# A change to a kernel

A Trainium2 kernel in Tile. Each change is traced through the code before it is run; then its result is given, and at the end why.

## The inputs

From the reference program:

~~~python
D_MODEL = 1024
BATCH = 1
SEQ = 512
DEPTH = 2
GRID_W = 64
CTX_LEN = 256
N_MOD = 6
FFN_HIDDEN = -(-8 * D_MODEL // (3 * 256)) * 256
NORM_EPS = 1e-6
FOURIER_WIDTH = D_MODEL // 2
FOURIER_GROUPS = 4
FOURIER_GROUP_DIM = FOURIER_WIDTH // FOURIER_GROUPS
SSD_HEAD_DIM = 64
SSD_INNER = 3 * D_MODEL // 2
SSD_HEADS = SSD_INNER // SSD_HEAD_DIM
SSD_GROUPS = 4
SSD_HEADS_PER_GROUP = SSD_HEADS // SSD_GROUPS
SSD_STATE = 128
SSD_CONV = 5
SSD_CHUNK = 128
SSD_XBC = SSD_INNER + 2 * SSD_GROUPS * SSD_STATE
DT_MIN = 0.001
DT_MAX = 0.1
EVEN_IN = FOURIER_WIDTH + SSD_INNER + SSD_XBC + 2 * SSD_HEADS
EVEN_SPLIT = [FOURIER_WIDTH, FOURIER_WIDTH + SSD_INNER, FOURIER_WIDTH + SSD_INNER + SSD_XBC]
EVEN_OUT = FOURIER_WIDTH + SSD_INNER
ATTN_HEADS = D_MODEL // 128
ATTN_QK_DIM = 64
ATTN_V_DIM = 2 * ATTN_QK_DIM
QK_WIDTH = ATTN_HEADS * 2 * ATTN_QK_DIM
ATTN_WIDTH = ATTN_HEADS * ATTN_V_DIM
ATTN_SCALE = ATTN_QK_DIM ** -0.5
Q_BLOCK = 128
ROPE_BASE = 10000.0
~~~

The reference program's inputs, by name, type and shape:

~~~text
x: float32 [1, 512, 1024]
c: float32 [1, 1024]
ctx: float32 [1, 256, 1024]
c_ctx: float32 [1024]
mod_w: float32 [2, 1024, 6144]
mod_b: float32 [2, 6144]
norm_g: float32 [2, 4, 1024]
ffn_w_gate: float32 [2, 1024, 2816]
ffn_w_up: float32 [2, 1024, 2816]
ffn_w_down: float32 [2, 2816, 1024]
ev_w_in: float32 [1, 1024, 4656]
ev_conv_w: float32 [1, 5, 2560]
ev_conv_b: float32 [1, 2560]
ev_dt_bias: float32 [1, 2, 24]
ev_a_log: float32 [1, 2, 24]
ev_d_skip: float32 [1, 2, 24]
ev_gnorm_g: float32 [1, 1536]
ev_w_out: float32 [1, 2048, 1024]
od_w_in: float32 [1, 1024, 4096]
od_lambda: float32 [1, 4, 64]
od_subln_g: float32 [1, 128]
od_conv_w: float32 [1, 31, 512]
od_conv_b: float32 [1, 512]
od_cnorm_g: float32 [1, 512]
od_cnorm_b: float32 [1, 512]
od_w_out: float32 [1, 1536, 1024]
~~~

## The kernel

This version passes the check below. Parts that the changes do not touch are left out, as marked.

~~~python
import math
from contextlib import ExitStack
import concourse.bass as bass
import concourse.tile as tile
from concourse import mybir
from concourse._compat import with_exitstack
F32 = mybir.dt.float32
F32R = mybir.dt.float32r
I32 = mybir.dt.int32
AF = mybir.ActivationFunctionType
ALU = mybir.AluOpType
AX = mybir.AxisListType
# ... lines 13 to 15 left out
SEQ = 512
CTX = 256
T = SEQ + CTX
KT = 8
NH = 22
EPS = 1e-6
GW = 384
# ... lines 23 to 48 left out
def backbone_kernel(ctx, tc, xt, vec, dtrow, dskip, lam, w_mod, w_gate, w_up, w_down, w_in0, w_out0, w_in1, w_out1,
                    consts, dft_c, dft_l, rope, out):
    nc = tc.nc
    def pool(es, name, bufs=1, space=None, side=None):
        kw = {}
        if space is not None:
            kw["space"] = space
        if space is not DRAM:
            kw["reuse_waits"] = "tile"
        if side is not None:
            kw["side"] = side
        return es.enter_context(tc.tile_pool(name=name, bufs=bufs, **kw))
    dram = pool(ctx, "dram", 1, DRAM)
    cst = pool(ctx, "cst")
    big = pool(ctx, "big")
# ... lines 64 to 81 left out
    def split(raw, hi, lo, eng=None):
        nc.scalar.copy(hi, raw)
        (eng or nc.vector).tensor_tensor(out=lo, in0=raw, in1=f32(hi), op=SUB)
    class Weights:
        def __init__(self, es, raw, n, pool_every=0, haste=0):
            self.haste = haste
            self.p = pool(es, "wp", side="right")
            self.raw_bufs, self.n, self.every, self.count = raw, n, pool_every, 0
        def raw(self, src, n=1024):
            r = self.p.tile([128, 1024], F32, tag="raw", name="raw", bufs=self.raw_bufs)
            self.last = nc.sync.dma_start(out=r[:, 0:n], in_=src).ins
            return r
        def unit(self, src):
            r = self.r = self.raw(src)
            w = self.p.tile([128, 2, 1024], F32R, tag="w", name="w", bufs=self.n)
            hi, lo = w[:, 0], w[:, 1]
            self.count += 1
            with tc.high_priority(offset=self.haste):
                split(r, hi, lo, nc.gpsimd if self.every and self.count % self.every == 0 else None)
            return hi, lo
    def mm3(parts, lhs, rhs, start, stop):
        (lh, ll), (rh, rl) = lhs, rhs
        for i, (a, b) in enumerate(((lh, rh), (lh, rl), (ll, rh))):
            for dst, sl in parts:
                nc.tensor.matmul(dst, a, b[:, sl], start=(start and i == 0), stop=(stop and i == 2))
    LAT, CTXS, ALL = slice(0, SEQ), slice(SEQ, T), slice(0, T)
    BLK = [slice(0, 256), slice(256, 512), slice(512, 768)]
    def parts(ps, nt=T):
        r = [(ps[:, LAT], LAT)]
        if nt == T:
            r.append((ps[:, CTXS], CTXS))
        return r
    def proj(dst, unit, xh, xl):
        hi, lo = unit
        hi = hi.rearrange("p (k m) -> p k m", k=KT)
        lo = lo.rearrange("p (k m) -> p k m", k=KT)
        for k in range(KT):
            mm3(dst, (hi[:, k, :], lo[:, k, :]), (xh[:, k, :], xl[:, k, :]), k == 0, k == KT - 1)
    def proj_blocks(ps, unit, xh, xl, nt):
        for b in BLK[:nt // 256]:
            proj([(ps[:, b], b)], unit, xh, xl)
    mod = cst.tile([128, 2, 2, 6, KT], F32, name="mod")
    silc = cst.tile([128, KT, 2], F32, name="silc")
    gate_g = cst.tile([128, 2, 2, 2, KT], F32, name="gate_g")
    in_g = cst.tile([128, 2, 2, 2, KT], F32, name="in_g")
    nc.scalar.activation(silc, vcol(V_C, 16).rearrange("p (k w) -> p k w", w=2), AF.Silu)
    def mod_done(l, w, j):
        if j in (1, 4):
            n = 0 if j == 1 else 2
            nc.vector.scalar_tensor_tensor(out=in_g[:, l, w, j // 3, :], in0=mod[:, l, w, j, :], scalar=1.0,
                                           in1=vcol(V_NORMG + l * 32 + n * 8, 8), op0=ADD, op1=MUL)
        if j in (2, 5):
# ... lines 134 to 147 stand in the diff
                if w == 0 and k == 0:
                    nc.vector.tensor_scalar(out=acc, in0=raw, scalar1=s, scalar2=None, op0=MUL)
                elif w == 0:
                    nc.vector.scalar_tensor_tensor(out=acc, in0=raw, scalar=s, in1=acc, op0=MUL, op1=ADD)
                elif k == 0:
                    nc.scalar.activation(acc, raw, AF.Identity, scale=s)
                else:
                    nc.scalar.activation(raw, raw, AF.Identity, scale=s)
                    nc.gpsimd.tensor_tensor(out=acc, in0=acc, in1=raw, op=ADD)
# ... lines 157 to 163 stand in the diff
            reds.append(red)
        yield
        yield
        for w, red in enumerate(reds):
            ps = psum1()
            nc.tensor.matmul(ps[:, 0:32], sel, red, start=True, stop=True)
            pk = modp.tile([128, KT, 4], F32, tag="mpk", name="mpk", bufs=2)
            nc.vector.tensor_tensor(out=pk, in0=ps[:, 0:32].rearrange("p (k q) -> p k q", q=4),
                                    in1=qmask.unsqueeze(1).to_broadcast([128, KT, 4]), op=MUL)
            m1 = modp.tile([128, KT], F32, tag="mm1", name="mm1", bufs=2)
            nc.vector.tensor_reduce(out=m1, in_=pk, axis=AX.X, op=ADD)
            nc.vector.tensor_tensor(out=mod[:, l, w, j, :], in0=m1, in1=vcol(V_MODB + l * 48 + j * 8, 8), op=ADD)
            mod_done(l, w, j)
        yield
    def chain(*gens):
        for g in gens:
            yield from g
    def step(gen, n=1):
        for _ in range(n):
            if next(gen, "end") == "end":
                return
    def step_after(gen, n, after):
        with ExitStack() as st:
            for i in after:
                st.enter_context(tc.issue_after(i))
            step(gen, n)
    def drain(gen):
        for _ in gen:
# ... lines 192 to 195 left out
    def rsqrt(y, src, count):
        n = src.shape[-1]
# ... lines 198 to 200 left out
        nc.vector.tensor_scalar(out=v, in0=src, scalar1=1.0 / count, scalar2=EPS, op0=MUL, op1=ADD)
# ... lines 202 to 212 left out
        ps = psum1()
# ... lines 214 to 232 left out
    def squares(src, sq=None):
        if sq is None:
            sq = nrm[0].tile([128, 6, 384], F32, tag="sq", name="sq", bufs=nrm[2])
            sq = sq.rearrange("p a b -> p (a b)")[:, 0:2048].rearrange("p (k t) -> p k t", k=KT)
        nc.scalar.activation(sq, src, AF.Square)
# ... lines 238 to 242 left out
    def both(f):
        f(nc.vector, 0, KV)
        f(nc.gpsimd, KV, KT)
    def scale_rows(t, src, r):
        both(lambda e, a, b: e.tensor_tensor(out=t[:, a:b], in0=src[:, a:b], in1=bk(r, b - a), op=MUL))
# ... lines 248 to 255 left out
    def affine2(t, xh, xl):
        act = nc.scalar.copy(xh[:, 0:4], t[:, 0:4])
        nc.vector.tensor_tensor(out=xl[:, 0:4], in0=t[:, 0:4], in1=f32(xh[:, 0:4]), op=SUB)
        nc.vector.tensor_copy(xh[:, 4:8], t[:, 4:8])
        dve = nc.vector.tensor_tensor(out=xl[:, 4:6], in0=t[:, 4:6], in1=f32(xh[:, 4:6]), op=SUB)
        pool_ = nc.gpsimd.tensor_tensor(out=xl[:, 6:8], in0=t[:, 6:8], in1=f32(xh[:, 6:8]), op=SUB)
        turned[:] = [dve.ins, act.ins, pool_.ins]
    def affine(t, l, w, half, xh, xl):
        affine1(t, l, w, half)
        affine2(t, xh, xl)
    def gate(t, src, g):
        nc.gpsimd.tensor_tensor(out=t[:, KV:KT], in0=src[:, KV:KT],
                                in1=g[:, KV:KT].unsqueeze(2).to_broadcast([128, KT - KV, 256]), op=MUL)
    def scale_both(t, src, g, r):
        for k in range(KV):
            nc.vector.scalar_tensor_tensor(out=t[:, k], in0=src[:, k], scalar=g[:, k:k + 1], in1=r, op0=MUL, op1=MUL)
        nc.gpsimd.tensor_tensor(out=t[:, KV:KT], in0=t[:, KV:KT], in1=bk(r, KT - KV), op=MUL)
    def shift_split(t, m, xh, xl):
        for k in range(KT):
            c = m[:, k:k + 1]
            if k in (2, 5):
                nc.vector.tensor_scalar(out=xh[:, k], in0=t[:, k], scalar1=c, scalar2=None, op0=ADD)
            else:
                act = nc.scalar.activation(xh[:, k], t[:, k], AF.Identity, bias=c)
            dve = nc.vector.scalar_tensor_tensor(out=xl[:, k], in0=t[:, k], scalar=c, in1=f32(xh[:, k]), op0=ADD,
                                                 op1=SUB)
        turned[:] = [dve.ins, act.ins]
# ... lines 283 to 287 left out
    class Turn:
        def __init__(self, o, h, l, half, xh, xl, nl=None, nhalf=None):
            self.o, self.h, self.l, self.half, self.xh, self.xl, self.nl, self.nhalf = o, h, l, half, xh, xl, nl, nhalf
        @hasty
        def r1(self, b):
# ... lines 293 to 295 left out
            gate(o, o, gate_g[:, self.l, b.start // SEQ, self.half])
        @hasty
        def r2(self, b, psum1):
            o, h = self.o[:, :, b], self.h[:, :, b]
            r = rstd(psum1, self.sq[b.start][:, 0:2], 1024)
            scale_both(o, o, gate_g[:, self.l, b.start // SEQ, self.half], r)
            both(lambda e, a, c: e.tensor_tensor(out=h[:, a:c], in0=h[:, a:c], in1=o[:, a:c], op=ADD))
        @hasty
        def q2(self, b):
            squares(self.h[:, :, b], self.o[:, :, b])
            gate(self.o[:, :, b], self.h[:, :, b], in_g[:, self.nl, b.start // SEQ, self.nhalf])
        @hasty
        def p1(self, b, psum1):
            o, h = self.o[:, :, b], self.h[:, :, b]
            scale_both(o, h, in_g[:, self.nl, b.start // SEQ, self.nhalf], rstd(psum1, o[:, 0:2], 1024))
        @hasty
        def p2(self, b, psum1=None):
            if psum1 is not None:
                self.p1(b, psum1)
            self.ready = getattr(self, "ready", []) + [b]
            shift_split(self.o[:, :, b], mod[:, self.nl, b.start // SEQ, 3 * self.nhalf], self.xh[:, :, b],
                        self.xl[:, :, b])
        def whole(self):
            for b in sorted(self.ready, key=lambda b: b.start == 256):
                nc.gpsimd.tensor_tensor(out=self.o[:, :, b], in0=f32(self.xh[:, :, b]), in1=f32(self.xl[:, :, b]),
                                        op=ADD)
            return self.o
# ... lines 323 to 332 left out
    def accumulate(psf, acc, units, ys, first, sls, ms=range(KT)):
        for m in ms:
            ps = psf()
            for i, (u, y) in enumerate(zip(units, ys)):
                mm3([(ps[:, s], s) for s in sls], (u[0][:, m * 128:(m + 1) * 128], u[1][:, m * 128:(m + 1) * 128]),
                    y, i == 0, i == len(units) - 1)
            s = slice(sls[0].start, sls[-1].stop)
            if first:
                nc.scalar.copy(acc[:, m, s], ps[:, s])
            else:
                nc.vector.tensor_tensor(out=acc[:, m, s], in0=acc[:, m, s], in1=ps[:, s], op=ADD)
    def accumulate1(psf, acc, units, ys, first, sls, ms=range(KT)):
        for m in ms:
            for s in sls:
                ps = psf()[:, 0:s.stop - s.start]
                for i, (u, y) in enumerate(zip(units, ys)):
                    mm3([(ps, s)], (u[0][:, m * 128:(m + 1) * 128], u[1][:, m * 128:(m + 1) * 128]),
                        y, i == 0, i == len(units) - 1)
                if first:
                    nc.scalar.copy(acc[:, m, s], ps)
                else:
                    nc.vector.tensor_tensor(out=acc[:, m, s], in0=acc[:, m, s], in1=ps, op=ADD)
    xh0 = big.tile([128, KT, T], F32R, tag="S0", name="xh0")
    xl0 = big.tile([128, KT, T], F32R, tag="S1", name="xl0")
# ... lines 357 to 372 left out
    with ExitStack() as es:
        tp = pool(es, "dtp")
        fp = pool(es, "fp")
        psp = pool(es, "ps", 1, PSUM)
        wts = Weights(es, 4, 4, 0, 0)
        modp = pool(es, "modp")
# ... lines 379 to 382 left out
        def psmm(i=None):
            if i is None:
# ... lines 385 to 392 left out
        def norm_x(b):
# ... lines 394 to 396 left out
            halves = [ps[:, 512:768], ps[:, 0:512]]
            st = rstd_stages(lambda: halves.pop(0), sq[:, 0:2], 1024)
# ... lines 399 to 404 left out
        def scaled(b):
            g = in_g[:, 0, b.start // SEQ, 0]
            for h in range(2):
                ks = slice(4 * h, 4 * h + 4)
# ... lines 409 to 416 left out
        def shifted(b):
            m = mod[:, 0, b.start // SEQ, 0]
# ... lines 419 to 426 left out
        def head_unit(k):
            hu.append(wts.unit(w_in0[k]))
            hraw.append(wts.r)
        def mod_raw(j, k):
            tag = ("mraw", "mraw", "mraw", "macc0", "macc1")[k % 5]
            raw = modp.tile([128, 1024], F32, tag=tag, name="mraw", bufs=3 if k % 5 < 3 else 1)
            return raw, nc.sync.dma_start(out=raw, in_=w_mod[0, j, k]).ins
        def mod_sum(mps, raw, k):
            for n in range(2):
                nc.tensor.matmul(mps[n][0:2, :], silc[:, k, :], raw[:, n * 512:(n + 1) * 512],
                                 start=(k == 0), stop=(k == KT - 1))
        def mod_turn(mps, j):
            mrow = np_.tile([2, 1024], F32, tag="mrow", name="mrow", bufs=1)
            mt = psmm(2)[:, 0:16].rearrange("p (k w) -> p k w", w=2)
            for i in range(2):
                (nc.vector.tensor_copy, nc.scalar.copy)[i](mrow[:, i * 512:(i + 1) * 512], mps[i][0:2, :])
                for q in range(4):
                    b = i * 4 + q
                    turn = nc.tensor.transpose(mt[:, b, :], mrow[:, b * 128:(b + 1) * 128], ident[0:2, 0:2]).ins
# ... lines 446 to 452 left out
        for k in range(KT):
            raw, lead = mod_raw(1, k)
            mod_sum(mps, raw, k)
# ... lines 456 to 460 left out
        es.enter_context(tc.issue_after(lead))
# ... lines 462 to 464 left out
        hps = [psmm() for _ in hu]
        scaled(BLK[0])
        mps = [psum1() for i in range(2)]
        raws = [mod_raw(0, k)[0] for k in range(KT)]
# ... lines 469 to 502 left out
        after = list(turned)
        modgen = chain(*[mod_vec(modp, psum1, 0, j, True, 3) for j in (2,)])
        rows = tp.tile([128, 2, 48], F32, name="rows")
# ... lines 506 to 508 left out
        def dt_stage():
            def t288(name, tag=None):
                return tp.tile([128, 6, 48], F32, tag=tag or name, name=name)
            dr = tp.tile([48, T], F32, tag="at", name="dr")
# ... lines 513 to 556 left out
            at = tp.tile([48, T], F32, tag="at", name="at")
# ... lines 558 to 569 left out
        def f_split(ps, head=None):
# ... lines 571 to 636 left out
    with ExitStack() as es:
        sp = pool(es, "ssd")
        psp = pool(es, "ps", 1, PSUM)
        wts = Weights(es, 3, 4, 3, 300)
# ... lines 641 to 644 left out
            return psp.tile([128, 512], F32, tag="mm", name="ps_mm", bufs=4)
        def psum1():
            return psp.tile([128, 512], F32, tag="s", name="ps_s", bufs=2)
        def z_block(b):
            us = []
            def item(c):
                if c == 0:
                    for i in range(2):
                        u = wts.unit(w_in0[UI_Z + 2 * b + i])
                        us.append([x.rearrange("p (k n) -> p k n", k=4) for x in u])
                zs = xp.tile([128, 256], F32, tag="zs", name="zs", bufs=2)
                ps = ps1()[:, 0:256]
                tok = slice(c * 128, c * 128 + 128)
                for k in range(KT):
                    u = us[k // 4]
                    mm3([(ps, slice(0, 256))], (xh0[:, k, tok], xl0[:, k, tok]),
# ... lines 661 to 668 left out
        def xbc_unit(G, i):
# ... lines 670 to 675 left out
            u = wts.unit(w_in0[UI_XBC + ti])
# ... lines 677 to 691 left out
        def xbc_tok(G, i, co):
            dst, q = (G.xtok, i) if i < 3 else (G.btok, 0)
            for h in range(2):
# ... lines 695 to 698 left out
                nc.scalar.copy(dst[:, h * 3:h * 3 + 3, q * 128:q * 128 + 128],
                               pt[:, 0:GW].rearrange("p (c n) -> p c n", c=3))
        def xbc_items(G):
            cos = []
            def item(i):
                if i < 5:
                    cos.append(xbc_unit(G, i))
# ... lines 706 to 712 left out
        def states(G, c, d, s_in):
            xe = sq_.tile([128, GW], F32, tag="xe", name="xe", bufs=2)
            for a in range(2):
                hs = slice(a * 192, a * 192 + 192)
# ... lines 717 to 721 left out
            if s_in is None:
                nc.scalar.copy(so, ps[:, 0:GW])
            else:
                for a in range(2):
                    hs = slice(a * 192, a * 192 + 192)
# ... lines 727 to 731 left out
        def decay(G, c, a):
            g = G.g
            r0 = (2 * g + a) * 6
            if a == 0:
                cl = slice(coff(c), coff(c) + 128)
# ... lines 737 to 759 left out
        def diag(G, c, a, ex):
            if a == 0:
                G.py = psp.tile([128, GW], F32, tag="y", name="ps_y", bufs=1)
            for h in range(3):
                hs = slice((a * 3 + h) * 64, (a * 3 + h) * 64 + 64)
                nc.tensor.matmul(G.py[:, hs], ex[:, h, :], G.xtok[:, c, hs], start=True, stop=True)
        def ssd_y(G, c, sf, sb):
            g = G.g
            cl = slice(coff(c), coff(c) + 128)
# ... lines 769 to 771 left out
            for d, s in ((0, sf), (1, sb)):
                if s is None:
# ... lines 774 to 777 left out
                for a in range(2):
                    hs = slice(a * 192, a * 192 + 192)
# ... lines 780 to 789 left out
            if c % 2 == 1:
                G.late.append(lambda: ssd_out(G, (c - 1, c)))
# ... lines 792 to 812 left out
        def ssd(G):
# ... lines 814 to 825 left out
            for c in (4, 5, 0, 1, 2, 3):
                sf = s
                s = states(G, c, 0, s) if c != 3 else None
                for a in range(2):
# ... lines 830 to 834 left out
                    if a == 1:
                        late.append(lambda c=c, sf=sf: ssd_y(G, c, sf, sbs[c]))
# ... lines 837 to 842 left out
        modp = pool(esm, "modp")
        modgen = chain(*[mod_vec(modp, psum1, 0, j, True, 3) for j in (3, 4)])
        groups = []
        for g in range(4):
            G = Group()
            G.g = g
            groups.append(G)
        def merge(a, b):
            r, ia, ib = [], 0, 0
            while ia < len(a) or ib < len(b):
                if ib == len(b) or (ia < len(a) and ia * len(b) <= ib * len(a)):
                    r.append(a[ia])
                    ia += 1
                else:
                    r.append(b[ib])
# ... lines 858 to 864 left out
        sq_ = pool(es, "ssq")
        zmap = {0: [2], 1: [3, 4], 2: [5]}
        state = {}
        def load_y(k):
            r = wts.raw(yd[k], n=T)
            j = 2 * (k % 4)
            h, lo = state["ys"][:, j, :], state["ys"][:, j + 1, :]
            split(r[:, 0:T], h, lo)
            return h, lo
        def out_group(ks_):
            units, ys = [], []
            def item(m):
                if m == 0:
                    for k in ks_:
                        units.append(wts.unit(w_out0[k]))
                        ys.append(load_y(k))
                accumulate1(ps1, state["acc"], units, ys, ks_[0] == 0, [LAT, CTXS], [m])
            return [(0.5 * len(ks_), 0, lambda m=m: item(m)) for m in range(KT)]
        last = []
        def last_out(b, m):
            ys4 = state["ys"].rearrange("p (k a) t -> p k a t", a=2)
            if not last:
                last.extend(wts.unit(w_out0[k]) for k in range(13, 16))
            if m == 0:
                split(state["y3"][:, :, b], ys4[:, 1:4, 0, b], ys4[:, 1:4, 1, b])
            accumulate1(ps1, state["acc"], last, [(ys4[:, j, 0], ys4[:, j, 1]) for j in range(1, 4)], False, [b], [m])
        for g in range(4):
# ... lines 892 to 895 left out
            else:
                state["acc"] = big.tile([128, KT, T], F32, tag="S0", name="acc")
                state["ys"] = big.tile([128, KT, T], F32R, tag="S1", name="ys")
                esx.close()
                cp = nrm[0] = pool(es, "cp", side="right")
                state["h"] = cp.tile([128, KT, 256], F32, name="h_c")
                nc.sync.dma_start(out=state["h"], in_=xt[:, :, BLK[2]])
                turnc = Turn(state["acc"], Shift(state["h"], SEQ), 0, 0, None, None, 0, 1)
# ... lines 904 to 906 left out
                fills.append((0.1, 11, lambda: turnc.r1(BLK[2])))
# ... lines 908 to 913 left out
            done, spent, i = 0, 0, 0.0
            for i, _ in enumerate(ssd(groups[g])):
                at = 0.5 * (i + 1) if i < 5 else i - 2.5
                while done < len(fills) and spent < total * (at + FILL_LEAD) / 15.5 and fills[done][1] <= i:
                    spent += fills[done][0]
                    fills[done][2]()
                    done += 1
            for f in fills[done:]:
# ... lines 922 to 927 left out
    acc = state["acc"]
# ... lines 929 to 933 left out
    xh = big2.tile([128, KT, T], F32R, tag="F0", name="xh")
    xl = big2.tile([128, KT, T], F32R, tag="F1", name="xl")
    turn0 = Turn(acc, res, 0, 0, xh, xl, 0, 1)
    def pre0(psum1, head):
# ... lines 938 to 951 left out
            nc.scalar.dma_start(out=rd[:, :, blk], in_=res[:, :, blk])
        head(b)
        return t.whole()
    def spare0():
        tq = big2.tile([128, KT, T], F32R, tag="R", name="tq")
        q = [tq[:, i:i + 2].rearrange("p a (b t) -> p (a b) t", b=2) for i in range(0, KT, 2)]
        return (q[0], q[1]), (q[2], q[3])
    class Quarters:
        def __init__(self, es, raw_bufs, n):
            self.p, self.raw_bufs, self.n = pool(es, "wp", side="right"), raw_bufs, n
        def raw(self, src):
            r = self.p.tile([128, 1024], F32, tag="raw", name="raw", bufs=self.raw_bufs)
            nc.sync.dma_start(out=r, in_=src)
            return r
        def quarter(self, r):
# ... lines 967 to 975 stand in the diff
            return t
    def column(u, m):
        return [w[:, m % 4 * 128:m % 4 * 128 + 128] for w in u[m // 4]]
    def strassen_inputs(t, xh, xl, nt, hid, spare):
        n = nt // 2
        h0, h1 = slice(0, n), slice(n, nt)
        lo, hi = slice(0, 4), slice(4, 8)
        def sub_(a, b, out):
            nc.vector.tensor_tensor(out=out, in0=a, in1=b, op=SUB)
        def flat(s):
            return hid[:, s:s + 2].rearrange("p a t -> p (a t)")[:, 0:4 * n].rearrange("p (k t) -> p k t", k=4)
        b11, b12, b21, b22 = t[:, lo, h0], t[:, lo, h1], t[:, hi, h0], t[:, hi, h1]
        sub_(b12, b11, b11)
        sub_(b22, b12, b12)
        sub_(b22, b11, b22)
        sub_(b21, b22, b21)
        ops = dict(B11=(xh[:, lo, h0], xl[:, lo, h0]), B21=(xh[:, hi, h0], xl[:, hi, h0]),
                   B22=(xh[:, hi, h1], xl[:, hi, h1]), T1=(xh[:, lo, h1], xl[:, lo, h1]), T2=spare[0], T3=spare[1],
                   T4=(flat(4), flat(6)))
        for name, src in (("T2", b22), ("T1", b11), ("T3", b12), ("T4", b21)):
            split(src, *ops[name])
        return ops
    def ffn(l, xh, xl, nt, pre, extra, post, spare):
        with ExitStack() as es:
            hp = nrm[0] = pool(es, "hp")
# ... lines 1001 to 1008 stand in the diff
                return psp.tile([128, 512], F32, tag="mm", name="ps_mm", bufs=6)
            def psum1():
                return psp.tile([128, 512], F32, tag="s", name="ps_s", bufs=2)
            def temps():
                return hp.tile([128, 6, 384], F32, tag="sq", name="temps", bufs=1)
            def rows(bs):
                r = [(bs[0], LAT)]
                if len(bs) > 1:
                    r.append((bs[1][:, 0:256], CTXS))
                return r
            def whole(parts_, u):
                for k in range(KT):
                    mm3(parts_, column(u, k), (xh[:, k, :], xl[:, k, :]), k == 0, k == KT - 1)
            todo = [(w, 2 * i + j) for i in range(NH // 2) for w in (0, 1) for j in range(2)]
            if nu == 3:
                todo[1], todo[2] = todo[2], todo[1]
            hu = [wts.unit((w_gate, w_up)[w][l, i]) for w, i in todo[:nu]]
            hps = {wi: [bank() for _ in range(nt // 512 + (nt > 512))] for wi in todo[:nu]}
            def head(b):
                for u, bs in zip(hu, hps.values()):
                    p = bs[0][:, b] if b.start < SEQ else bs[1][:, 0:256]
                    whole([(p, b)], u)
# ... lines 1031 to 1043 stand in the diff
                for k in range(4):
# ... lines 1045 to 1052 stand in the diff
                s2 = wts.temp(s1, a11, SUB)
                us2 = wts.quarter(s2)
                u12 = wts.quarter(a12)
                us1 = wts.quarter(s1)
# ... lines 1057 to 1071 stand in the diff
                def gate_part(j, s, a, b=None):
                    if b is not None:
                        e = nc.gpsimd if (j, s) == (1, h1) else nc.vector
                        e.tensor_tensor(out=sg[:, j, s], in0=a, in1=b, op=ADD)
                        a = sg[:, j, s]
                    nc.scalar.activation(sg[:, j, s], a, AF.Silu)
                def up_part(j, s, a, b=None):
                    e = nc.gpsimd if (j, s) == (1, h1) else nc.vector
                    if b is not None:
                        c = temp()
                        e.tensor_tensor(out=c, in0=a, in1=b, op=ADD)
                        a = c
                    e.tensor_tensor(out=sg[:, j, s], in0=sg[:, j, s], in1=a, op=MUL)
                for w, mat, part in ((0, w_gate, gate_part), (1, w_up, up_part)):
                    if (w, i) in hps or i == 0:
                        for j in range(2):
                            if (w, i + j) in hps:
                                bs = hps[w, i + j]
                            else:
                                bs = [bank() for _ in range(nt // 512 + (nt > 512))]
                                whole(rows(bs), wts.unit(mat[l, i + j]))
# ... lines 1093 to 1100 stand in the diff
                return ys
            def down(acc, units, ys, first, sls):
                for m in range(KT):
                    for s in sls:
                        ps = bank()[:, 0:s.stop - s.start]
                        for i, (u, y) in enumerate(zip(units, ys)):
                            mm3([(ps, s)], column(u, m), y, i == 0, i == len(units) - 1)
                        if first:
                            nc.scalar.copy(acc[:, m, s], ps)
                        else:
                            nc.vector.tensor_tensor(out=acc[:, m, s], in0=acc[:, m, s], in1=ps, op=ADD)
            sls = [h0, h1] if nt == T else [LAT]
            kept = [[], []]
# ... lines 1114 to 1122 stand in the diff
                    kept[0] += units
# ... lines 1124 to 1132 stand in the diff
        xl2 = big2.tile([128, KT, T], F32R, tag="F1", name="xl2")
        res = big2.tile([128, KT, T], F32, tag="R", name="res0")
        for blk in BLK:
            nc.scalar.dma_start(out=res[:, :, blk], in_=rd[:, :, blk])
        t = turns[1] = Turn(acc, res, 0, 1, xh2, xl2, 1, 0)
        a, b, c = BLK
        accb(a)
        t.r1(a)
        accb(b)
        t.r2(a, psum1)
        t.r1(b)
        t.q2(a)
# ... lines 1145 to 1151 left out
    ffn(0, xh, xl, T, pre0, extra0, post0, spare0)
    turn1 = turns[1]
    xh2, xl2 = turn1.xh, turn1.xl
    with ExitStack() as es:
        lp = nrm[0] = pool(es, "lp")
# ... lines 1157 to 1159 left out
        psp = pool(es, "ps", 1, PSUM)
        wts = Weights(es, 2, 3, 3, 0)
        def ps1():
            return psp.tile([128, 512], F32, tag="mm", name="ps_mm", bufs=2)
        def ps2():
            return psp.tile([128, 512], F32, tag="at", name="ps_at", bufs=2)
        rt = lp2.tile([128, 2, SEQ], F32, name="rt")
# ... lines 1167 to 1178 left out
        ysl = big.tile([128, 12, SEQ], F32R, tag="S1", name="ysl")
        slots = list(range(4))
        def tile_y(k):
            j = slots.pop(0)
            yk[k] = (ysl[:, 2 * j, :], ysl[:, 2 * j + 1, :], j)
            return yk[k][:2]
        def take_y(k):
            if k >= 8:
                split(cvs[k - 8], *tile_y(k))
            hi, lo, j = yk.pop(k)
            return hi, lo, j
        def glu(i):
            pa, pg = ps1(), ps1()
            for p, w in ((pa, UO_U + i), (pg, UO_U + 4 + i)):
                proj([(p, LAT)], wts.unit(w_in1[w]), xh2, xl2)
            return glu_gate(pa, pg)
        def glu_gate(pa, pg):
            sg = lp2.tile([128, SEQ], F32, tag="rs", name="sg", bufs=1)
            nc.scalar.activation(sg, pg, AF.Sigmoid)
            vp = lp2.tile([128, SEQ + 30], F32, tag="vp", name="vp", bufs=2)
            nc.gpsimd.memset(vp[:, 0:15], 0.0)
            nc.gpsimd.memset(vp[:, 527:542], 0.0)
            nc.vector.tensor_tensor(out=vp[:, 15:527], in0=sg, in1=pa, op=MUL)
            return vp
        def conv(i, vp, js):
            cv = cvs[i]
            for j in js:
                if j == 0:
                    nc.scalar.activation(cv, vp[:, 0:SEQ], AF.Identity, scale=vcol(V_CW31 + i * 31),
                                         bias=vcol(V_CB31 + i))
                elif i in POOLED:
                    t = sx[:, (i * 31 + j) % 8, :]
                    c = vcol(V_CW31 + i * 31 + j)
                    if j % 8 < 4:
                        nc.scalar.activation(t, vp[:, j:j + SEQ], AF.Identity, scale=c)
                    else:
                        nc.gpsimd.tensor_tensor(out=t, in0=vp[:, j:j + SEQ], in1=c.to_broadcast([128, SEQ]), op=MUL)
                    nc.gpsimd.tensor_tensor(out=cv, in0=cv, in1=t, op=ADD)
                else:
                    nc.vector.scalar_tensor_tensor(out=cv, in0=vp[:, j:j + SEQ], scalar=vcol(V_CW31 + i * 31 + j),
                                                   in1=cv, op0=MUL, op1=ADD)
        def colsum(ts, tag):
            a = lp2.tile([128, SEQ], F32, tag=tag, name="ca", bufs=1)
            b = lp.tile([128, SEQ], F32, tag="sq", name="cb", bufs=1)
# ... lines 1223 to 1226 left out
        def conf_mean():
# ... lines 1228 to 1230 left out
            mean = lp2.tile([128, SEQ], F32, tag="rs", name="mean", bufs=1)
            nc.scalar.mul(mean, ps, 1.0 / 512)
            sqs = []
            for i in range(4):
                nc.gpsimd.tensor_tensor(out=cvs[i], in0=cvs[i], in1=mean, op=SUB)
                q = lp2.tile([128, SEQ], F32, tag=("vp", "vp", "kr", "kr")[i], name="cq", bufs=2)
                nc.scalar.activation(q, cvs[i], AF.Square)
                sqs.append(q)
# ... lines 1239 to 1245 left out
        def out_group(ks_, sl=LAT):
            units = [wts.unit(w_out1[k]) for k in ks_]
            ys = [take_y(k) for k in ks_]
            accumulate1(ps1, acc3, units, [y[:2] for y in ys], first[0], [sl])
            slots.extend(y[2] for y in ys)
            first[0] = False
        shuf = [(i + 16) % 32 for i in range(32)]
        def rotate(ps, c):
            s = lp2.tile([128, SEQ], F32, tag="rs", name="rs", bufs=1)
# ... lines 1255 to 1259 left out
        HF = [slice(0, 64), slice(64, 128)]
        class Head:
            pass
        def head_q(H, ps=None):
            if ps is None:
                ps = ps1()
                proj([(ps, LAT)], wts.unit(w_in1[UO_Q + H.h]), xh2, xl2)
            qr = lp2.tile([128, T], F32, tag="kr", name="qr", bufs=2)[:, LAT]
            rotate(ps, qr)
            H.qa = [ysl[:, 10 + H.h % 2, :], lp.tile([128, SEQ], F32R, tag="qa", name="qa", bufs=2)]
# ... lines 1270 to 1274 left out
        def head_k(H):
            pl, pc = ps1(), ps1()[:, 0:256]
            proj([(pl, LAT), (pc, CTXS)], wts.unit(w_in1[UO_K + H.h]), xh2, xl2)
# ... lines 1278 to 1285 left out
        def head_v(H):
            pl, pc = ps1(), ps1()[:, 0:256]
            proj([(pl, LAT), (pc, CTXS)], wts.unit(w_in1[UO_V + H.h]), xh2, xl2)
# ... lines 1289 to 1293 left out
            for a in range(2):
                pv = ps1()[:, 0:GW]
                for c in range(3):
                    cl = slice((3 * a + c) * 128, (3 * a + c) * 128 + 128)
                    nc.tensor.transpose(pv[:, c * 128:c * 128 + 128], vt[:, cl], ident)
                sl = slice(a * GW, a * GW + GW)
                split(pv, H.vh[:, sl], H.vl[:, sl])
        def scores(H, qb):
            qsl = slice(qb * 128, qb * 128 + 128)
            H.p, sms = [], []
            for c in range(2):
                pS = psp.tile([128, T], F32, tag="S", name="ps_S", bufs=2)
                for sl in (LAT, CTXS):
                    nc.tensor.matmul(pS[:, sl], H.qa[c][:, qsl], H.ks[c][:, sl], start=True, stop=False)
                for sl in (LAT, CTXS):
                    nc.tensor.matmul(pS[:, sl], H.qb[HF[c], qsl], H.ks[c][HF[c], sl], start=False, stop=True)
# ... lines 1310 to 1316 left out
                H.p.append(p)
                sms.append(sm)
# ... lines 1319 to 1324 left out
        def turn_w(H, qb, p0):
# ... lines 1326 to 1328 left out
            dst = slice(qb % 2 * 128, qb % 2 * 128 + 128)
            for a in range(2):
                pw = ps2()[:, 0:GW]
                for c in range(3):
                    cl = slice((3 * a + c) * 128, (3 * a + c) * 128 + 128)
                    nc.tensor.transpose(pw[:, c * 128:c * 128 + 128], p0[:, cl], ident)
                split(pw.rearrange("p (c n) -> p c n", c=3), H.wh[:, 3 * a:3 * a + 3, dst],
                      H.wl[:, 3 * a:3 * a + 3, dst])
        def mix_v(H, qp):
            po = ps2()[:, 0:256]
            for c in range(6):
                cl = slice(c * 128, c * 128 + 128)
                mm3([(po, slice(0, 256))], (H.vh[:, cl], H.vl[:, cl]), (H.wh[:, c, :], H.wl[:, c, :]),
                    c == 0, c == 5)
            if qp == 0:
                H.od = lp.tile([128, SEQ], F32, tag="od", name="od", bufs=1)
            nc.scalar.copy(H.od[:, qp * 256:qp * 256 + 256], po)
        def sub_norm(H, sl):
            sq = lp.tile([128, SEQ], F32, tag="sq", name="sq", bufs=1)[:, 0:sl.stop - sl.start]
            od = H.od[:, sl]
# ... lines 1349 to 1351 left out
            def rest():
# ... lines 1353 to 1358 left out
                split(od, yk[H.h][0][:, sl], yk[H.h][1][:, sl])
            later.append(rest)
        hs = []
        for h in range(8):
            H = Head()
            H.h = h
            hs.append(H)
        hu = [wts.unit(w_in1[k]) for k in (UO_U, UO_U + 4, UO_Q)]
        hps = [ps1(), ps1(), ps2()]
        def head1(b):
            for u, p in zip(hu, hps):
# ... lines 1370 to 1377 left out
        sx = big.tile([128, 12, SEQ], F32, tag="S0", name="sx")
# ... lines 1379 to 1381 left out
        vps = [glu_gate(hps[0], hps[1])]
        head_q(hs[0], hps[2])
        head_k(hs[0])
        head_v(hs[0])
        extra = {0: [lambda: vps.append(glu(1))], 1: [lambda: vps.append(glu(2))], 2: [lambda: vps.append(glu(3))], 4: [lambda: out_group((0, 1))], 5: [lambda: out_group((2, 3))]}
# ... lines 1387 to 1395 left out
        for h in range(7):
            H = hs[h]
            fills = [lambda: head_k(hs[h + 1]), lambda: head_q(hs[h + 1]), lambda: head_v(hs[h + 1])]
            fills += extra.get(h, [])
            n, done = len(fills), 0
            for qb in range(4):
                p0 = scores(H, qb)
                for q, n_ in zip(taps, (4, 4)):
                    for _ in range(n_):
                        if q and q[0][0] < len(vps):
                            conv(q[0][0], vps[q[0][0]], [q[0][1]])
                            q.pop(0)
                while done < n and done < (qb + 1) * n / 4:
                    fills[done]()
                    done += 1
                flush()
                late.append(lambda H=H, qb=qb, p0=p0: turn_w(H, qb, p0))
                if qb % 2 == 1:
                    late.append(lambda H=H, qp=qb // 2: mix_v(H, qp))
                    if qb == 3:
                        late.append(lambda H=H: sub_norm(H, LAT))
# ... lines 1417 to 1422 left out
        lp3 = pool(es, "lp3")
# ... lines 1424 to 1428 left out
        for j, blk in enumerate((a, b)):
            for i in range(4):
                cvy[j, 8 + i] = (xh3[:, 4 * j + i, CTXS], xl3[:, 4 * j + i, CTXS])
                split(cvs[i][:, blk], *cvy[j, 8 + i])
# ... lines 1433 to 1436 left out
        def out_half(units, ks_, j):
            ys = [cvy[j, k] if k > 7 else tuple(y[:, (a, b)[j]] for y in yk[k][:2]) for k in ks_]
# ... lines 1439 to 1447 left out
        def units(ks_):
# ... lines 1449 to 1474 left out
        with tc.high_priority(offset=400):
            sub_norm(H, b)
        out_half(units((8, 9)), (8, 9), 1)
        with tc.high_priority(offset=400):
# ... lines 1479 to 1540 left out
def _layout(inputs):
# ... lines 1542 to 1545 left out
    def units(w):
# ... lines 1547 to 1582 left out
def kernel(**inputs):
# ... lines 1584 to 1591 left out
    for name in _INS:
        a = _np.ascontiguousarray(data[name])
        arrays[f"in_{name}_dram"] = a
        args.append(nc.dram_tensor(f"in_{name}_dram", a.shape, _mybir.dt.from_np(a.dtype), kind="ExternalInput").ap())
    for i, (shape, dtype) in enumerate(_OUTS):
        dt = _mybir.dt.from_np(_np.dtype(dtype))
        args.append(nc.dram_tensor(f"out_{i}_dram", shape, dt, kind="ExternalOutput").ap())
# ... lines 1599 to 1603 left out
~~~

## The check

Each version is built for the chip and then run in the instruction-level simulator with its race detector on. The run must end, and the outputs must be finite and agree with the reference within bounds. A version can fail by a data race, a semaphore race, a deadlock, NaN or inf, wrong values, a read of memory that it has not written, or a refusal by the build. The simulator fills memory that was never written with NaN and refuses most reads of bytes that still belong to an earlier tile. Tile gives a tile its slot at its first write; tiles of one tag take their slots in the order in which the code first writes them, while other ready work may be reordered; a deadlock over slots is found when the kernel is built.

## Change 1, to the kernel above

~~~diff
--- before.py
+++ after.py
@@ -134,14 +134,10 @@
             n = 1 if j == 2 else 3
             nc.vector.tensor_tensor(out=gate_g[:, l, w, j // 3, :], in0=mod[:, l, w, j, :],
                                     in1=vcol(V_NORMG + l * 32 + n * 8, 8), op=MUL)
-    def mod_vec(modp, psum1, l, j, both, nb=3, raws=None):
-        def raw_tile():
-            if raws is None:
-                return modp.tile([128, 1024], F32, tag="mraw", name="mraw", bufs=nb)
-            return raws.p.tile([128, 1024], F32, tag="raw", name="mraw", bufs=raws.raw_bufs)
+    def mod_vec(modp, psum1, l, j, both, nb=3):
         accs = [modp.tile([128, 1024], F32, tag="macc%d" % w, name="macc", bufs=1) for w in range(2 if both else 1)]
         for k in range(KT):
-            raw = raw_tile()
+            raw = modp.tile([128, 1024], F32, tag="mraw", name="mraw", bufs=nb)
             nc.sync.dma_start(out=raw, in_=w_mod[l, j, k])
             for w, acc in enumerate(accs):
                 s = silc[:, k, w:w + 1]
@@ -157,7 +153,7 @@
             yield
         reds = []
         for w, acc in enumerate(accs):
-            tr = raw_tile()
+            tr = modp.tile([128, 1024], F32, tag="mraw", name="mtr", bufs=nb)
             nc.vector.transpose(out=tr, in_=acc)
             red = modp.tile([128, 32], F32, tag="mred", name="mred", bufs=2)
             nc.vector.tensor_reduce(out=red, in_=tr.rearrange("p (b i) -> p b i", i=32), axis=AX.X, op=ADD)
@@ -967,9 +963,10 @@
             w = self.p.tile([128, 2, 512], F32R, tag="w", name="w", bufs=self.n)
             split(r, w[:, 0], w[:, 1])
             return w[:, 0], w[:, 1]
+        def halves(self, r):
+            return [self.quarter(r[:, i * 512:i * 512 + 512]) for i in range(2)]
         def unit(self, src):
-            r = self.raw(src)
-            return [self.quarter(r[:, i * 512:i * 512 + 512]) for i in range(2)]
+            return self.halves(self.raw(src))
         def temp(self, a, b, op):
             t = self.p.tile([128, 512], F32, tag="t", name="wt", bufs=3)
             nc.gpsimd.tensor_tensor(out=t, in0=a, in1=b, op=op)
@@ -1001,8 +998,8 @@
             nrm[1] = 256
             modp = pool(es, "modp") if l == 0 else None
             psp = pool(es, "ps", 1, PSUM)
-            nu = 3 if nt == T else 6
-            wts = Quarters(es, (4, 3)[l], (8, 12)[l])
+            nu = 3 if nt == T else 5
+            wts = Quarters(es, 4, (6, 10)[l])
             n = nt // 2
             h0, h1 = slice(0, n), slice(n, nt)
             def bank():
@@ -1031,13 +1028,15 @@
             t = pre(psum1, head)
             hid = big.tile([128, KT, T], F32R, tag="S1", name="hid")
             after = list(turned)
-            gen = extra(wts, modp, psum1)
+            gen = extra(modp, psum1)
             tmp = temps()
             turn = [0]
             def temp():
                 turn[0] += 1
                 return tmp[:, turn[0] % 6, 0:n]
             ops = {}
+            def background():
+                step_after(gen, 1, after)
             def product(u, name):
                 ps = bank()[:, 0:n]
                 xh_, xl_ = ops[name]
@@ -1045,8 +1044,14 @@
                     mm3([(ps, slice(0, n))], [w[:, k * 128:k * 128 + 128] for w in u], (xh_[:, k, :], xl_[:, k, :]),
                         k == 0, k == 3)
                 return ps
-            def strassen(w, i, done):
-                ra, rb = wts.raw(w[l, i]), wts.raw(w[l, i + 1])
+            ahead = [(w, i) for i in range(0, NH, 2) for w in range(3) if w == 2 or i and (w, i) not in hps]
+            loads = []
+            def load_next():
+                if ahead:
+                    w, i = ahead.pop(0)
+                    loads.append([wts.raw((w_gate, w_up, w_down)[w][l, i + j]) for j in range(2)])
+            def strassen(i, done):
+                ra, rb = loads.pop(0)
                 a11, a12, a21, a22 = ra[:, 0:512], ra[:, 512:1024], rb[:, 0:512], rb[:, 512:1024]
                 s1 = wts.temp(a21, a22, ADD)
                 u11 = wts.quarter(a11)
@@ -1057,15 +1062,19 @@
                 us3 = wts.quarter(wts.temp(a11, a21, SUB))
                 us4 = wts.quarter(wts.temp(a12, s2, SUB))
                 u22 = wts.quarter(a22)
+                load_next()
                 v1, v5, x, y, z = (temp() for _ in range(5))
                 nc.scalar.copy(v1, product(u11, "B11"))
                 nc.vector.tensor_tensor(out=x, in0=v1, in1=product(us2, "T2"), op=ADD)
                 done(0, h0, v1, product(u12, "B21"))
+                background()
                 nc.scalar.copy(v5, product(us1, "T1"))
                 nc.gpsimd.tensor_tensor(out=z, in0=x, in1=v5, op=ADD)
                 nc.vector.tensor_tensor(out=y, in0=x, in1=product(us3, "T3"), op=ADD)
+                background()
                 done(1, h1, y, v5)
                 done(0, h1, z, product(us4, "B22"))
+                background()
                 done(1, h0, y, product(u22, "T4"))
             def gate_up(i):
                 sg = hp.tile([128, 2, nt], F32, tag="sg", name="sg", bufs=1)
@@ -1093,8 +1102,8 @@
                             for p, s in rows(bs):
                                 part(j, s, p)
                     else:
-                        strassen(mat, i, part)
-                    step_after(gen, 4, after)
+                        strassen(i, part)
+                    background()
                 ys = [[hid[:, 4 * (i == NH - 2) + 2 * j + p, 0:nt] for p in range(2)] for j in range(2)]
                 for j in range(2):
                     split(sg[:, j], *ys[j])
@@ -1114,9 +1123,11 @@
             for i in range(0, NH, 2):
                 ys = gate_up(i)
                 if i == 0:
+                    load_next()
                     ops.update(strassen_inputs(t, xh, xl, nt, hid, spare()))
                     acc = big.tile([128, KT, T], F32, tag="S0", name="facc")
-                units = [wts.unit(w_down[l, i + j]) for j in range(2)]
+                units = [wts.halves(r) for r in loads.pop(0)]
+                load_next()
                 if i < NH - 4:
                     down(acc, units, ys, i == 0, sls)
                 else:
@@ -1124,9 +1135,8 @@
                     kept[1] += ys
             drain(gen)
             post(acc, psum1, lambda b: down(acc, kept[0], kept[1], False, [b]))
-    def extra0(wts, modp, psum1):
-        return chain(mod_vec(modp, psum1, 0, 5, True, raws=wts),
-                     *[mod_vec(modp, psum1, 1, j, j < 2, raws=wts) for j in range(6)])
+    def extra0(modp, psum1):
+        return chain(mod_vec(modp, psum1, 0, 5, True, 2), *[mod_vec(modp, psum1, 1, j, j < 2, 2) for j in range(6)])
     turns = {}
     def post0(acc, psum1, accb):
         xh2 = big2.tile([128, KT, T], F32R, tag="F0", name="xh2")
~~~

### Trace

1. Hunks in diff order.
 - `mod_vec`: `raw_tile` is gone. `raw` and the transpose target `tr` are always `modp` tiles, tag `mraw`, `bufs=nb`.
 - `Quarters`: new `halves(r)`; `unit` becomes `halves(raw(src))`.
 - `ffn` setup: `nu` 6 to 5 when `nt` is not `T`; raw bufs (4, 3) to 4; tag `w` bufs (8, 12) to (6, 10).
 - `extra` loses `wts`; `background()` is added.
 - `ahead`, `loads`, `load_next`; `strassen(i, done)` pops its pair of raws.
 - `load_next()` and three `background()` calls inside `strassen`.
 - `gate_up`: `strassen(i, part)`, then `background()` in place of four steps.
 - Main loop: `load_next()` at i == 0, `units` from `loads.pop(0)`, then `load_next()`.
 - `extra0`: `mod_vec` with nb = 2.

2. `mod_vec`. The DMA writes each `raw` before the multiplies read it, and `nc.vector.transpose(out=tr, in_=acc)` writes `tr` before `tensor_reduce`. With two `mraw` slots, trip k = 2 reuses the slot of k = 0, whose readers belong to trip 0 and come earlier. For w = 0 and w = 1 the two `tr` tiles take one slot each and are read by their own reduce. Slots are taken in code order. `modp` exists for l == 0, and only `extra0` is printed as using it. Nothing is stuck here.

3. Space. A `raw` or `mraw` tile is 1024 * 4 = 4096 bytes per partition; a `w` tile `[128, 2, 512]` is also 4096. Layer 0: `mraw` adds 2 * 4096 = 8192, `w` drops 2 * 4096 = 8192, net 0. Layer 1: raw +4096, `w` -8192, net -4096. There is no growth to fear from these terms.

4. Does `loads` deliver the matrix that each consumer expects? The filter reads `w == 2 or (i and (w, i) not in hps)`. Layer 0: `todo[:3]` after the swap is (0,0), (1,0), (0,1), so `ahead` is (2,0), (0,2), (1,2), (2,2), (0,4), ... Consumption at i = 0: `gate_up` takes the `i == 0` branch, (1,1) through `wts.unit`; then `load_next()` loads (2,0), which `units` pops, and `load_next()` loads (0,2). At i = 2, strassen for w = 0 pops (0,2) and loads (1,2); w = 1 pops (1,2) and loads (2,2); the down step pops (2,2) and loads (0,4). At i = 20 strassen w = 1 loads (2,20), the down step pops it, and the last `load_next` finds `ahead` empty. The orders agree.

5. Layer 1: `hps` holds (0,0), (0,1), (1,0), (1,1), (0,2). `ahead` is (2,0), (1,2), (2,2), (0,4), ... At i = 2, w = 0 is in `hps`, so j = 0 uses its bank and j = 1 runs `wts.unit(mat[l, 3])` on a fresh bank. Then w = 1 pops (1,2). Agreement again. Five head banks out of six `mm` bufs leave one free, so the (0,3) bank has a slot.

6. Can the raw slots lock? At each `load_next` the prior pair has had its last read written in the code: in `strassen` it follows `u22 = wts.quarter(a22)`, and in the loop it follows `halves`. At most a pair in use plus a pair ahead, 4 of 4, is involved. The (0,3) unit in layer 1 adds one to the waiting pair (1,2), giving 3. This closes.

7. `background()` inside `strassen`: it may write `psum1` tiles (tag `s`, two bufs) and `modp` tiles; it touches no `mm` bank and no `w` tile. When `gen` is exhausted, `next(gen, "end")` returns "end". Fewer steps per iteration are made up by `drain(gen)` before `post`. Values are the same.

8. Tag `w`, the head. Layer 0: 3 units are 6 quarters in 6 slots; layer 1: 5 units are 10 quarters in 10 slots. All are read again for each block by `head`, and they fit exactly.

9. Tag `w`, `strassen`: seven quarters u11, us2, u12, us1, us3, us4, u22 with 6 slots. The seventh waits for the matmuls of `product(u11, "B11")`, which need only u11 and a bank. Products run in the same order as the quarters, so a smaller count delays the work without making a cycle. Even with two free slots, u12 waits for u11's product, us1 for us2's, and so on.

10. Tag `w`, the end of the loop. How many quarters live past `gate_up`? `if i < NH - 4` is false for i = 18 and i = 20 (NH = 22), and there `kept[0] += units`. Each `units` is two raws through `halves`, thus 2 * 2 = 4 `w` tiles. Over both trips, 8 `w` tiles are kept. They are read in `post(acc, psum1, lambda b: down(acc, kept[0], kept[1], False, [b]))`.

11. Layer 0 has 6 slots; the earlier count was 8, exactly this number. Name the tiles A0, A1, B0, B1 (i = 18) and C0, C1, D0, D1 (i = 20). During `gate_up(20)` the first four stay held and two slots serve the seven quarters of each `strassen` pass (step 9). After that C0 and C1 take the last two slots. D0's first write, the ACT copy in `split`, needs a release.

12. Could any of A0 to C1 be released first? A tile is released after all of its accessors. `post0` calls `accb(a)` and then `accb(b)`, and each runs `down` over m = 0..7 with `column(u, m)` taking `u[m // 4]` for all four units. So A0, B0 and C0 are read for m = 0..3, and A1, B1 and C1 for m = 4..7, in each block. Their last reads come in `accb(b)` or later.

13. Could the scheduler move those reads ahead of D0's? A group in one bank is A, B, C, then D with `stop` only at `i == len(units) - 1`; its bank is freed only after the vector add, which needs D. Releasing even A0 takes four m-groups in each of two printed blocks, 8 open groups, against 6 `mm` bufs. The seventh group needs a bank freed by a group whose D matmul is done, and D0 or D1 has no slot. The same count holds for A1, B1, C1. So D0 waits on a release, which waits on banks, which wait on D0. Reordering does not break the cycle.

14. Layer 1 keeps the same 8 quarters in 10 slots, so it fits, and there two slots remain.

15. Weighing: load order, raw slots, space, head banks and `mod_vec` close. The `w` count in layer 0 does not: 8 live tiles against 6 slots, on every schedule. The expected outcome is a slot deadlock over tag `w` at the end of `ffn(0, ...)`, found when the kernel is built.

Verdict before the run: it deadlocks (chance of passing: 3 in 100).

### Result

The version deadlocked.

~~~text
DeadlockException: Deadlock detected!
Tile w_12291 (needed by I-12292, InstTensorCopy from kernel.py::83) is waiting for a slot of tag 'w' (without tag= or offset=, a tile's tag is its name) of pool 'wp' (bufs=6); all of that tag's slots are held by w_11978, w_11981, w_11984, w_11987, w_12285, w_12288.
Tile ps_mm_12387 (needed by I-12388, InstMatmult from kernel.py::106) is waiting for a slot of tag 'mm' of pool 'ps' (bufs=6); all of that tag's slots are held by ps_mm_12303, ps_mm_12317, ps_mm_12331, ps_mm_12345, ps_mm_12359, ps_mm_12373.
If the tiles on a line above must be live at the same time, raise bufs= for their tag or give some of them another tag.
  line 1609, in kernel: with _tile.TileContext(nc, schedule_with_timeline_sim=True) as tc:
~~~

## Trying a fix

Steps 10 to 13 found this. w_11978 to w_11987 are A0 to B1, w_12285 and w_12288 are C0 and C1, and w_12291 is D0. ps_mm_12387 is the seventh group behind six open ones. Layer 0 must keep fewer `w` tiles.

~~~diff
--- before.py
+++ after.py
@@ -1129,5 +1129,5 @@
                 units = [wts.halves(r) for r in loads.pop(0)]
                 load_next()
-                if i < NH - 4:
+                if i < NH - (2, 4)[1 - l] if l == 1 else i < NH - 2:
                     down(acc, units, ys, i == 0, sls)
                 else:
~~~

placeholder Chance of passing: 1 in 100.

The patched version gave wrong values.

~~~text
output 0 (1, 512, 1024): relative error 2.900e-02 (under 2e-2 is asked for); farthest at (0, 313, 507): -0.9860657453536987 for -1.5543291568756104
~~~

### A second try, on top of the first

The first fault is gone: the build ends. Its line was clumsy, since `(2, 4)[1 - l]` is 2 for l == 1, so both layers keep only i = 20. The values show a second fault, from `nu` going 6 to 5, which step 5 passed over. In layer 1 `todo[:5]` ends with (0, 2), so (0, 3) is computed in `gate_up(2)` by `whole` from `xh` and `xl`. At i == 0 `strassen_inputs` has already written T1 over `xh[:, lo, h1]` and `xl[:, lo, h1]`, tokens 256 to 511; the message's farthest token, 313, lies there. Both members of a pair must be in the head or both in `strassen`. `nu` = 4 gives this inside 10 `w` slots; 6 needs 12. Layer 0's (1, 1) runs before the overwrite.

~~~diff
--- before.py
+++ after.py
@@ -999,5 +999,5 @@
             modp = pool(es, "modp") if l == 0 else None
             psp = pool(es, "ps", 1, PSUM)
-            nu = 3 if nt == T else 5
+            nu = 3 if nt == T else 4
             wts = Quarters(es, 4, (6, 10)[l])
             n = nt // 2
@@ -1129,5 +1129,5 @@
                 units = [wts.halves(r) for r in loads.pop(0)]
                 load_next()
-                if i < NH - (2, 4)[1 - l] if l == 1 else i < NH - 2:
+                if i < NH - 2:
                     down(acc, units, ys, i == 0, sls)
                 else:
~~~

With four head units, layer 1 covers exactly i = 0, and `ahead` becomes (2, 0), (0, 2), (1, 2), (2, 2), which matches the pops. The head takes 8 of 10 `w` slots and 4 of 6 banks, and no tile grows. The second edit only writes plainly what already ran. What remains is a left-out caller that counts head units, or another value fault hidden under this one; both look unlikely. Chance of passing: 89 in 100.

The patched version passed the check.

The run confirms both repairs together, in the simulator and not on a chip; keeping only i = 20 ended the deadlock by itself. The patch cures both faults, and gives up one of five layer 1 head units and the kept i = 18 pair. Layer 1 did not need the latter: 8 kept quarters fit 10 slots. The rule that both members of a pair must be in the head or both in `strassen` is too strong: layer 0's (1, 1) is split off safely. The first forecast, "placeholder", gave no reason; the 1 in 100 beside it rightly pointed to a failure.

## Why change 1 failed

A tile that needs a slot while all of its tag's slots are held waits until an earlier tile of its tag is released; the message gives this. Before the change layer 0 had 8 slots, exactly the 8 quarters kept for `post`. With `if i < NH - 2`, the i = 18 pair is used up in the loop, four quarters are kept, and six slots suffice.

The second rule comes from the code. Tile orders a read after the write that precedes it in the code, so a late `whole` correctly waits and then reads what `strassen_inputs` left in `xh` and `xl`. Nothing races and no byte is unwritten, so only the values can show it. Every `whole` on those tensors therefore has to stand before that call. With `nu` = 6 the head took (0, 3) together with (0, 2), and that protected it. With `nu` = 4 both go through `strassen`, which expects the changed inputs.

On a chip. The build stops while the instructions are being ordered, so no program exists and nothing reaches a chip.

The trace in hindsight. The verdict was right, on steps 10 to 13, but the trace missed the second fault. Step 5 saw `wts.unit(mat[l, 3])` at i = 2 and checked its bank and the load order, not the contents of `xh`. What it says of the bank and the load order holds.

Step 13 miscounts "8 open groups". Slots of one tag are first written in code order, so A0's last printed read, m = 3 of `accb(b)`, comes after all eight groups of `accb(a)`: 12 groups, and 16 for A1. The conclusion stands, since both exceed 6.

Step 7 is wrong that there are fewer steps per iteration, made up by `drain(gen)`. From i = 2 on in layer 0, two `strassen` passes with three calls each and two calls in `gate_up` give eight, as before. Only i = 0 takes fewer, 2 against 8. That makes 2 + 10 * 8 = 82 steps against 7 * 11 = 77 yields, so nothing is left to drain there.

The passing run of the patched version bears out layer 0's load order and the `mraw` reuse. It does not test layer 1 with five head units or with eight kept quarters. Steps 12 and 13 rest on the printed part of `post0`, whose tail is left out.

To carry over. When a change cuts `bufs` of a tag, count the tiles of that tag that stay live past the loop for a later reader, and check whether PSUM banks waiting on the unplaced tile block the reads that would release the others. When a change moves a read to a later place in the code, as here a product out of the head, check that what it reads has not been overwritten in the code before its new place.
